# A change to a kernel

A Trainium2 kernel in Tile. Each change is traced through the code before it is run; then its result is given, and at the end why.

## The inputs

From the reference program:

~~~python
D_MODEL = 1024
BATCH = 1
SEQ = 1024
DEPTH = 1
N_MEM = 256
A_HEADS = 4
A_HEAD_DIM = 64
A_V_DIM = 2 * A_HEAD_DIM
B_GROUPS = ((128, 1), (512, 4), (2048, 16))
B_HEADS_PER_GROUP = 4
B_HEAD_DIM = 128
C_HEADS = 4
C_HEAD_DIM = 128
N_BRANCHES = 3
BRANCH_WIDTH = 512
D_FF = -(-8 * D_MODEL // (3 * 256)) * 256
Q_BLOCK = 128
EPS = 1e-6
ALIBI_MAX_BIAS = 8.0
A_QK_COLS = A_HEADS * 2 * A_HEAD_DIM
A_V_COLS = A_HEADS * A_V_DIM
B_COLS = len(B_GROUPS) * B_HEADS_PER_GROUP * B_HEAD_DIM
C_Q_COLS = C_HEADS * C_HEAD_DIM
IN_SIZES = (A_QK_COLS, A_QK_COLS, A_V_COLS, B_COLS, B_COLS, B_COLS, C_Q_COLS)
D_IN = sum(IN_SIZES)
kernel_name = 'gated_hybrid_diff_dilated_memory_block'
_drawn_inputs = setup_inputs
def setup_inputs(seed: int = 0) -> dict:
    key = jax.random.key(seed)
    ks = jax.random.split(key, 32)
    L = DEPTH
    def nrm(k, shape, fan_in):
        return jax.random.normal(k, shape, jnp.float32) * fan_in ** -0.5
    def gain(k, shape):
        return 1.0 + 0.02 * jax.random.normal(k, shape, jnp.float32)
    def small(k, shape, scale):
        return scale * jax.random.normal(k, shape, jnp.float32)
    return {
        'x': jax.random.normal(ks[0], (BATCH, SEQ, D_MODEL), jnp.float32),
        'mem': jax.random.normal(ks[1], (BATCH, N_MEM, D_MODEL), jnp.float32),
        'norm_mix': gain(ks[2], (L, D_MODEL)),
        'w_in': nrm(ks[3], (L, D_MODEL, D_IN), D_MODEL),
        'w_gate': nrm(ks[4], (L, D_MODEL, N_BRANCHES * D_MODEL), D_MODEL),
        'b_gate': small(ks[5], (L, N_BRANCHES * D_MODEL), 0.02),
        'a_q_norm': gain(ks[6], (L, A_HEAD_DIM)),
        'a_k_norm': gain(ks[7], (L, A_HEAD_DIM)),
        'a_lambda_q1': small(ks[8], (L, A_HEAD_DIM), 0.1),
        'a_lambda_k1': small(ks[9], (L, A_HEAD_DIM), 0.1),
        'a_lambda_q2': small(ks[10], (L, A_HEAD_DIM), 0.1),
        'a_lambda_k2': small(ks[11], (L, A_HEAD_DIM), 0.1),
        'a_subln': gain(ks[12], (L, A_V_DIM)),
        'b_q_norm': gain(ks[13], (L, B_HEAD_DIM)),
        'b_k_norm': gain(ks[14], (L, B_HEAD_DIM)),
        'mem_norm': gain(ks[15], (L, D_MODEL)),
        'w_mem_kv': nrm(ks[16], (L, D_MODEL, 2 * C_HEADS * C_HEAD_DIM), D_MODEL),
        'c_q_norm': gain(ks[17], (L, C_HEAD_DIM)),
        'c_k_norm': gain(ks[18], (L, C_HEAD_DIM)),
        'w_branch': nrm(ks[19], (L, N_BRANCHES, BRANCH_WIDTH, D_MODEL), BRANCH_WIDTH),
        'w_out': nrm(ks[20], (L, D_MODEL, D_MODEL), D_MODEL),
        'norm_ffn': gain(ks[21], (L, D_MODEL)),
        'w_ffn_gate': nrm(ks[22], (L, D_MODEL, D_FF), D_MODEL),
        'w_ffn_up': nrm(ks[23], (L, D_MODEL, D_FF), D_MODEL),
        'w_ffn_down': nrm(ks[24], (L, D_FF, D_MODEL), D_FF),
    }
def setup_inputs(seed=0):
    import zlib
    import numpy as np
    out = dict(_drawn_inputs(seed))
    spreads = {}
    factors = {'norm_mix': 3.427,
     'b_gate': 8.0,
     'a_q_norm': 6.006,
     'a_k_norm': 6.427,
     'a_lambda_k1': 8.0,
     'a_lambda_q2': 8.0,
     'a_subln': 6.875,
     'b_q_norm': 8.0,
     'b_k_norm': 8.0,
     'mem_norm': 8.0,
     'c_q_norm': 8.0,
     'c_k_norm': 8.0,
     'norm_ffn': 3.985}
    for name, (base, spread) in spreads.items():
        noise = np.random.default_rng([zlib.crc32(name.encode()), seed]).standard_normal(out[name].shape)
        drawn = base * np.exp(spread * noise) if base else spread * noise
        out[name] = __import__('jax').numpy.asarray(drawn.astype(out[name].dtype))
    for name, factor in factors.items():
        out[name] = (out[name] * factor).astype(out[name].dtype)
    return out
~~~

## The kernel

This version passes the check below. Parts that the changes do not touch are left out, as marked.

~~~python
import math
from contextlib import ExitStack
import concourse.bass as bass
import concourse.tile as tile
from concourse import mybir
from concourse.masks import make_identity
from concourse._compat import with_exitstack
F32 = mybir.dt.float32
F32R = mybir.dt.float32r
F16 = mybir.dt.float16
I32 = mybir.dt.int32
AF = mybir.ActivationFunctionType
ALU = mybir.AluOpType
AX = mybir.AxisListType
PSUM = bass.MemoryType.PSUM
DRAM = bass.MemoryType.DRAM
P = 128
D = 1024
T = 1024
KT = D // P
NMEM = 256
AH = 4
BH = 4
DFF = 2816
NF = DFF // P
EPS = 1e-6
LAMBDA_INIT = 0.8 - 0.6
BIG = 1e30
XN = 6
NATB = 2
A_PRE = 3
G_C0, G_C, G_A0, G_A, G_B0, G_B = 1, 0.25, 4, 0.5, 13, 0.65
SLOPE_A = [2.0 ** (-8.0 * (i + 1) / AH) for i in range(AH)]
SLOPE_B = [2.0 ** (-8.0 * (i + 1) / 12) for i in range(12)]
UNITS = ([(h, 4 + h) for h in range(4)] + [(8, 9), (10, 11)] + [(12 + n, 24 + n) for n in range(12)]
         + [(36 + h, 40 + h) for h in range(4)] + [(44, 45), (46, 47)])
U_AQK, U_AV, U_BQK, U_BV = 0, 4, 6, 18
PK_NMIX, PK_NMEM, PK_NFFN, PK_BG = 0, 8, 16, 24
PK_AQ, PK_AK, PK_SUB, PK_BQ, PK_BK, PK_CQ, PK_CK = range(48, 55)
PK_LAM = 56
PK_COLS = PK_LAM + 4 * 64
@with_exitstack
def hybrid_block_kernel(ctx: ExitStack, tc: tile.TileContext, x, xT, mem, w_ab, w_cq, w_kv,
                        w_gate, w_br, w_out, w_fg, w_fu, w_fd, pk_d, strip_d, bias0_d, bias1_d, bias2_d, out):
    nc = tc.nc
    def pool(name, bufs=1, space=None, stack=ctx):
        kw = {} if space is None else {"space": space}
        return stack.enter_context(tc.tile_pool(name=name, bufs=bufs, **kw))
    def rsqrt(tp, val, mean, shape, tag):
        v, y, t = (tp.tile(shape, F32, name=m) for m in (tag + "v", tag + "y", tag + "t"))
        nc.vector.tensor_scalar(out=v, in0=val, scalar1=mean, scalar2=EPS, op0=ALU.mult, op1=ALU.add)
        nc.vector.tensor_scalar(out=t.bitcast(I32), in0=v.bitcast(I32), scalar1=1, scalar2=None,
                                op0=ALU.logical_shift_right)
        nc.vector.tensor_scalar(out=y.bitcast(I32), in0=t.bitcast(I32), scalar1=-1, scalar2=0x5F3759DF,
                                op0=ALU.mult, op1=ALU.add)
        for _ in range(3):
            nc.vector.tensor_mul(t, y, y)
            nc.vector.scalar_tensor_tensor(out=t, in0=t, scalar=-0.5, in1=v, op0=ALU.mult, op1=ALU.mult)
            nc.vector.scalar_tensor_tensor(out=y, in0=t, scalar=1.5, in1=y, op0=ALU.add, op1=ALU.mult)
        return y
    def copy_r(dst, src):
        nc.sync.dma_start(out=dst.bitcast(F32), in_=src.bitcast(F32))
    def rsqrt2(tp, val, n, shape, names):
        z, t = (tp.tile(shape, F32, name=m) for m in names)
        nc.scalar.activation(t, val, AF.Ln, bias=cst[:, {64: 0, 128: 1, D: 3}[n]:][:, :1])
        nc.scalar.activation(z, t, AF.Exp, bias=cst[:, 2:3], scale=-0.5)
        nc.vector.tensor_mul(t, z, z)
        nc.vector.scalar_tensor_tensor(out=t, in0=val, scalar=n * EPS, in1=t, op0=ALU.add, op1=ALU.mult)
        nc.vector.scalar_tensor_tensor(out=z, in0=t, scalar=1.5, in1=z, op0=ALU.subtract, op1=ALU.mult, reverse0=True)
        return z
    nc.scalar.preload_act_table_set("natural_log_exp_and_others")
    dram = pool("dram", space=DRAM)
    spill = [dram.tile([P, 4, T], F32, name=f"spill{b}") for b in range(3)]
    const = pool("const")
    ident = const.tile([P, P], F32, name="ident")
    make_identity(nc, ident)
    pk = const.tile([P, PK_COLS], F32, name="pk")
    nc.sync.dma_start(out=pk, in_=pk_d)
    cst = const.tile([P, 4], F32, name="cst")
    for i, v in enumerate((64 * EPS, 128 * EPS, -0.5 * math.log(2.0), D * EPS)):
        nc.vector.memset(cst[:, i:i + 1], v)
    ones = const.tile([P, P], F32, name="ones")
    nc.vector.memset(ones, 1.0)
    gk = const.tile([P, 4], F32, name="gk")
    for i, (a, b, dh) in enumerate(((PK_AQ, PK_AK, 64), (PK_BQ, PK_BK, 128), (PK_CQ, PK_CK, 128))):
        nc.vector.scalar_tensor_tensor(out=gk[:, i:i + 1], in0=pk[:, a:a + 1], scalar=-2.0 * float(dh) ** 0.5,
                                       in1=pk[:, b:b + 1], op0=ALU.mult, op1=ALU.mult)
    nc.vector.tensor_scalar(out=gk[:, 3:4], in0=pk[:, PK_SUB:PK_SUB + 1], scalar1=(1.0 - LAMBDA_INIT) * 16.0,
                            scalar2=None, op0=ALU.mult)
    lams = const.tile([P, 4], F32, name="lams")
    nlam = lams[:, 3:4]
    wp = pool("wp")
    mmp = pool("mmp", 2, PSUM)
    def load_pieces(src, nk, cols):
        kp = 512 // cols
        pieces = []
        for k0 in range(0, nk, 2 * kp):
            kn = min(2 * kp, nk - k0)
            raw = wp.tile([P, 1024], F32, name="raw", bufs=3)[:, :kn * cols]
            nc.sync.dma_start(out=raw.rearrange("p (a b) -> p a b", b=cols), in_=src[:, k0:k0 + kn])
            for k1 in range(0, kn, kp):
                w = min(kp, kn - k1) * cols
                r = raw[:, k1 * cols:k1 * cols + w]
                wh = wp.tile([P, 512], F32R, name="wh", bufs=8)[:, :w]
                wl = wp.tile([P, 512], F32R, name="wl", bufs=8)[:, :w]
                nc.scalar.copy(wh, r)
                nc.gpsimd.tensor_sub(wl, r, wh.bitcast(F32))
                pieces.append((wh, wl))
        def at(k):
            i = (k % kp) * cols
            return [t[:, i:i + cols] for t in pieces[k // kp]]
        return at
    big = pool("big", 16)
    hT = [[big.tile([P, 2, 512], F32R, name="t4") for _ in range(KT)] for _ in range(2)]
    att = ctx.enter_context(ExitStack())
    spp = pool("spp", 3, PSUM, att)
    tpp = pool("tpp", 2, PSUM, att)
    opp = pool("opp", 1, PSUM, att)
    small = pool("small", 3, stack=att)
    def ps_tile(pl, name):
        return pl.tile([P, 512], F32, name=name)
    def project(lhs, pair, w):
        ps = ps_tile(mmp, "mm").rearrange("p (a b) -> p a b", a=2)
        for i in range(2):
            cols = slice((2 * pair + i) * P, (2 * pair + i + 1) * P)
            for kt in range(KT):
                wh, wl = w(kt)
                aH, aL = (lhs[kt][:, s, cols] for s in range(2))
                nc.tensor.matmul(ps[:, i], lhsT=aH, rhs=wh, start=kt == 0, stop=False)
                nc.tensor.matmul(ps[:, i], lhsT=aH, rhs=wl, start=False, stop=False)
                nc.tensor.matmul(ps[:, i], lhsT=aL, rhs=wh, start=False, stop=kt == KT - 1)
        return ps
    def product(ps, w, nk, rhs):
        for k in range(nk):
            wh, wl = w(k)
            rh, rl = rhs(k)
            nc.tensor.matmul(ps, lhsT=wh, rhs=rh, start=k == 0, stop=False)
            nc.tensor.matmul(ps, lhsT=wh, rhs=rl, start=False, stop=False)
            nc.tensor.matmul(ps, lhsT=wl, rhs=rh, start=False, stop=k == nk - 1)
        return ps
    def h_at(c):
        return lambda k: (hT[c][k][:, 0], hT[c][k][:, 1])
    def norm_rows(nat, n, width):
        nat = nat[:, :n]
        seg = 256 // width
        ss = small.tile([P, 16], F32, name="ss")[:, :n * seg]
        for i in range(0, n, 2):
            sq = natp.tile([P, 2, 256], F32, name="sq", bufs=1)
            nc.scalar.activation(sq, nat[:, i:i + 2], AF.Square)
            nc.vector.reduce_sum(ss[:, i * seg:(i + 2) * seg], sq.rearrange("p a (s b) -> p (a s) b", b=width), axis=AX.X)
        rs = rsqrt2(small, ss, width, [P, n * seg], [f"n{n * seg}{m}" for m in "zw"])
        v = nat.rearrange("p a (s b) -> p (a s) b", b=width)
        nc.gpsimd.tensor_mul(v, v, rs[:, :, None].broadcast_to([P, n * seg, width]))
    def rows(n):
        return natp.tile([P, 4, 256], F32, name="nat")[:, :n]
    def store(d, c, nat):
        nc.sync.dma_start(out=d[c], in_=nat)
    def load_rows(pl, d, c):
        nat = pl.tile([P, 4, 256], F32, name="nat", bufs=NATB)
        nc.sync.dma_start(out=nat, in_=d[c])
        return nat
    def transposes(blocks):
        tp = ps_tile(tpp, "tp")
        for i, b in enumerate(blocks):
            nc.tensor.transpose(out=tp[:, i * P:(i + 1) * P], in_=b, identity=ident)
        return tp
    proj = [dram.tile([2, P, 4, 256], F32, name=f"proj{u}") for u in range(len(UNITS))]
    proj_c = [dram.tile([2, P, 4, 256], F32, name=f"projc{u}") for u in range(2)]
    h12 = [dram.tile([P, 2, 512], F32, name=f"h12_{k}") for k in range(4)]
    vd = [dram.tile([16, 64, P], F32, name=f"vd{h}") for h in range(BH)]
# ... lines 171 to 173 left out
    ckT = kvp.tile([P, 4, NMEM], F32, name="ckT")
    cV = kvp.tile([P, 2, 512], F32, name="cV")
# ... lines 176 to 182 left out
    with ExitStack() as pst:
        tq = pool("tq", 12, stack=pst)
        if True:
            mT = []
            for k in range(KT // 2):
                t = tq.tile([P, 2, 512], F32R, name="t4")
                mT += [t[:, :, :NMEM], t[:, :, NMEM:]]
            def norm_transpose(src, ntile, pkcol, dst, xp):
                xs, ss = [], small.tile([P, 4], F32, name="pss")
                for i in range(ntile):
                    t = xp.tile([P, D], F32, name="xn", bufs=XN)
# ... lines 194 to 231 left out
        for k in range(4):
            nc.sync.dma_start(out=h12[k], in_=hT[1][k].bitcast(F32))
            full = []
            for i in range(2):
                full.append(lp.tile([P, 2, 512], F32, name="rawp", bufs=3))
# ... lines 237 to 240 left out
            ta, tb = (lp.tile([P, 2, 512], F32, name="ws", bufs=3) for _ in range(2))
# ... lines 242 to 246 left out
            for i, t in enumerate((t1, t2_, t3, t4_)):
                d = (big if i == 0 else tq).tile([P, 2, 512], F32R, name="t4")
# ... lines 249 to 252 left out
        def bank():
            turn[0] += 1
            pl, name = ((mmp, "mm"), (spp, "sp"), (spp, "sp"), (mmp, "mm"), (spp, "sp"), (opp, "op"))[turn[0] % 6]
            return ps_tile(pl, name).rearrange("p (a b) -> p a b", a=2)
        def project2(u):
            raws = []
            for i in range(4):
                pl, name = ((wp, "raw"), (lp, "rawp"))[i % 2]
                r = pl.tile([P, 1024], F32, name=name, bufs=3)
# ... lines 262 to 265 left out
            def put(src):
                ps = []
                for k in range(2):
                    wh = wp.tile([P, 512], F32R, name="wh", bufs=8)
                    wl = wp.tile([P, 512], F32R, name="wl", bufs=8)
                    r = src[:, k * 512:(k + 1) * 512]
                    nc.scalar.copy(wh, r)
                    nc.gpsimd.tensor_sub(wl, r, wh.bitcast(F32))
                    ps.append((wh, wl))
                return lambda k: [t[:, (k % 2) * 256:(k % 2 + 1) * 256] for t in ps[k // 2]]
            def prod(w, op):
                for j in range(2):
                    ps = bank()
                    for i in range(2):
                        cols = slice((2 * j + i) * P, (2 * j + i + 1) * P)
                        for k in range(4):
                            wh, wl = w(k)
                            aH, aL = (hops[op][k][:, s, cols] for s in range(2))
                            nc.tensor.matmul(ps[:, i], lhsT=aH, rhs=wh, start=k == 0, stop=False)
                            nc.tensor.matmul(ps[:, i], lhsT=aH, rhs=wl, start=False, stop=False)
                            nc.tensor.matmul(ps[:, i], lhsT=aL, rhs=wh, start=False, stop=k == 3)
                    yield slice(2 * j, 2 * j + 2), ps
            s1, s2 = (lp.tile([P, 1024], F32, name="ws", bufs=3) for _ in range(2))
            us = [wp.tile([P, 2, 256], F32, name="eg", bufs=2), lp.tile([P, 2, 256], F32, name="pu", bufs=2)]
            w = put(a11)
            nc.vector.tensor_add(s1, a21, a22)
            nc.vector.tensor_sub(s2, s1, a11)
            nc.vector.tensor_sub(a11, a11, a21)
            for j, ps in prod(w, "11"):
                nc.scalar.copy(us[j.start // 2], ps)
            c11 = rows(4)
            for j, ps in prod(put(a12), "21"):
                nc.vector.tensor_add(c11[:, j], ps, us[j.start // 2])
            yield 0, 0, c11
            w = put(s2)
            nc.vector.tensor_sub(s2, a12, s2)
            for j, ps in prod(w, "T2"):
                nc.vector.tensor_add(us[j.start // 2], ps, us[j.start // 2])
            c21 = rows(4)
            for j, ps in prod(put(a11), "T3"):
                nc.vector.tensor_add(c21[:, j], ps, us[j.start // 2])
            c12, c22 = rows(4), rows(4)
            for j, ps in prod(put(s1), "T1"):
                nc.vector.tensor_add(c12[:, j], ps, us[j.start // 2])
                nc.vector.tensor_add(c22[:, j], ps, c21[:, j])
            yield 1, 1, c22
            for j, ps in prod(put(s2), "22"):
                nc.vector.tensor_add(c12[:, j], ps, c12[:, j])
            yield 0, 1, c12
            for j, ps in prod(put(a22), "T4"):
                nc.vector.tensor_sub(c21[:, j], c21[:, j], ps)
            yield 1, 0, c21
        for u in (U_AV, *range(U_AQK, U_AQK + 4, 2), *range(U_BV, U_BV + 6, 2), *range(U_BQK, U_BQK + 12, 2)):
            for i, c, nat in project2(u):
                if u < U_AV:
                    norm_rows(nat, 4, 64)
                elif U_BQK <= u < U_BV:
                    norm_rows(nat, 4, 128)
                store(proj[u + i], c, nat)
                if U_BV <= u < U_BV + BH:
                    nc.sync.dma_start(out=vd[u + i - U_BV].rearrange("(n r) j e -> (r j) n e", r=2)[:, 4 * c:4 * c + 4],
                                      in_=nat[:, :, 0:P])
        for k in range(4):
            hT[1][k] = big.tile([P, 2, 512], F32R, name="t4")
            nc.sync.dma_start(out=hT[1][k].bitcast(F32), in_=h12[k])
    gates = {}
    gate_order = [*range(0, KT), *range(2 * KT, 3 * KT), *range(KT, 2 * KT)]
    def early_gate(n):
        w = load_pieces(w_gate[n], KT, P)
        gates[n] = dram.tile([P, T], F32, name=f"gate{n}")
        for c in range(2):
            g = wp.tile([P, 512], F32, name="eg", bufs=2)
            nc.scalar.copy(g, product(ps_tile(mmp, "mm"), w, KT, h_at(c)))
            nc.sync.dma_start(out=gates[n][:, c * 512:(c + 1) * 512], in_=g)
    def some_gates(share, after=None):
        with ExitStack() as s_:
            if after is not None:
                s_.enter_context(tc.issue_after(after.ins))
            while gate_order and 24 - len(gate_order) < share:
                early_gate(gate_order.pop(0))
    with ExitStack() as st:
        cp = pool("cp", stack=st)
        some_gates(G_C0)
        for u in range(2):
            qT = [cp.tile([P, T], F32, name="cqT", bufs=4) for _ in range(2)]
            for c in range(2):
                nat = load_rows(cp, proj_c[u], c)
                for hh in range(2):
                    nc.vector.tensor_copy(qT[hh][:, c * 512:(c + 1) * 512],
                                          transposes([nat[:, i, hh * P:(hh + 1) * P] for i in range(4)]))
            for hh in range(2):
                h = 2 * u + hh
                for c in range(2):
                    pT = cp.tile([P, 2, 512], F32, name="cpT", bufs=2)
                    for i in range(4):
                        sp = ps_tile(spp, "sp")[:, :NMEM]
                        n = 4 * c + i
                        last = nc.tensor.matmul(sp, lhsT=qT[hh][:, n * P:(n + 1) * P], rhs=ckT[:, h], start=True, stop=True)
                        nm = small.tile([P, 2], F32, name="cnm")
                        nc.vector.tensor_reduce(out=nm[:, 0:1], in_=sp, op=ALU.min, axis=AX.X)
                        pr = cp.tile([P, NMEM], F32, name="cpr", bufs=3)
                        nc.scalar.activation(pr, sp, AF.Exp, bias=nm[:, 0:1], scale=-1.0, accum_out=nm[:, 1:2])
                        rl = small.tile([P, 1], F32, name="crl")
                        nc.vector.reciprocal(rl, nm[:, 1:2])
                        nc.vector.tensor_scalar(out=pr, in0=pr, scalar1=rl, scalar2=None, op0=ALU.mult)
                        tp = transposes([pr[:, k * P:(k + 1) * P] for k in range(2)])[:, :256]
                        nc.scalar.copy(pT[:, :, i * P:(i + 1) * P], tp.rearrange("p (a b) -> p a b", a=2))
                    op = ps_tile(opp, "op")
                    for k in range(2):
                        nc.tensor.matmul(op, lhsT=cV[:, k, h * P:(h + 1) * P], rhs=pT[:, k], start=k == 0, stop=k == 1)
                    oc = cp.tile([P, 512], F32, name="oc", bufs=2)
                    nc.vector.tensor_copy(oc, op)
                    nc.sync.dma_start(out=spill[2][:, h, c * 512:(c + 1) * 512], in_=oc)
                    some_gates(G_C0 + (2 * h + c + 1) * G_C, last)
    kst.close()
    with ExitStack() as st:
        ap = pool("ap", stack=st)
        some_gates(G_A0, last)
        def values(h):
            v = ap.tile([P, 4, 256], F32, name="nat", bufs=NATB).rearrange("p a b -> p (a b)").rearrange("p (k e) -> p k e", k=KT)
            for r2 in range(2):
                for s0 in range(2):
                    vs = proj[U_AV + h // 2].rearrange("c p (a b) e -> p c a b e", a=2)[64 * s0:64 * s0 + 64, :, r2, :,
                                                                                      (h % 2) * P:(h % 2 + 1) * P]
                    vd_ = v[64 * r2:64 * r2 + 64].rearrange("p (b t c) e -> p c t b e", b=2, t=2)[:, :, s0]
                    for r1 in range(2):
                        nc.sync.dma_start(out=vd_[:, r1], in_=vs[:, r1])
            vH = ap.tile([P, KT, P], F32R, name="vH")
            vL = ap.tile([P, KT, P], F32R, name="vL")
            nc.scalar.copy(vH, v)
            nc.gpsimd.tensor_sub(vL, v, vH.bitcast(F32))
            return vH, vL
        def queries_keys(h):
            strip = ap.tile([P, 27 * 64], F16, name="strip", bufs=2)
            nc.sync.dma_start(out=strip, in_=strip_d[h])
            nats = []
            QS = [ap.tile([P, T], F32R, name="qs", bufs=3) for c in range(2)]
            KA = [ap.tile([P, T], F32R, name="ka", bufs=3) for c in range(2)]
            KB = [ap.tile([P, T], F32R, name="kb", bufs=3) for c in range(2)]
            for c in range(2):
                nat = load_rows(ap, proj[U_AQK + h], c)
                nats.append(nat)
                tp = transposes([nat[:, i, 0:P] for i in range(4)])
                qh = ap.tile([P, 512], F32R, name="sth", bufs=2)
                ql = ap.tile([P, 512], F32R, name="stl", bufs=2)
                nc.scalar.copy(qh, tp)
                nc.vector.tensor_sub(ql, tp, qh.bitcast(F32))
                cs = slice(c * 512, (c + 1) * 512)
                for m in range(2):
                    ms = slice(64 * m, 64 * m + 64)
                    copy_r(QS[m][0:64, cs], qh[ms])
                    copy_r(QS[m][64:128, cs], ql[ms])
            for hi in range(2):
                tp = ps_tile(tpp, "tp")
                tv = tp.rearrange("p (s r j) -> p s r j", s=2, r=4)
                for r in range(4):
                    nc.tensor.transpose(out=tv[:, :, r], in_=nats[r // 2][:, (2 * r + hi) % 4, P:2 * P], identity=ident)
                kh = ap.tile([P, 512], F32R, name="sth", bufs=2)
                kl = ap.tile([P, 512], F32R, name="stl", bufs=2)
                nc.scalar.activation(kh, tp, AF.Copy, scale=gk[:, 0:1])
                nc.vector.scalar_tensor_tensor(out=kl, in0=tp, scalar=gk[:, 0:1], in1=kh.bitcast(F32),
                                               op0=ALU.mult, op1=ALU.subtract)
                cs = slice(hi * 512, (hi + 1) * 512)
                for m in range(2):
                    ms = slice(64 * m, 64 * m + 64)
                    copy_r(KA[m][0:64, cs], kh[ms])
                    copy_r(KA[m][64:128, cs], kl[ms])
                    copy_r(KB[m][0:64, cs], kl[ms])
                    copy_r(KB[m][64:128, cs], kh[ms])
            return strip, QS, KA, KB
        qk = queries_keys(0)
        for h in range(AH):
            strip, QS, KA, KB = qk
            vH, vL = values(h)
            for pair in range(4):
                if pair == A_PRE and h < AH - 1:
                    qk = queries_keys(h + 1)
                pts = [[ap.tile([P, 4, 256], F32R, name="pt", bufs=4) for _ in "HL"] for _ in range(2)]
                for e in range(2):
                    n = 2 * pair + e
                    off = (11 - (8 * (n % 2) + n // 2)) * 64
                    pr, lc = [], small.tile([P, 2], F32, name="alc")
                    for m in range(2):
                        tt = ap.tile([P, T], F32, name="s4", bufs=4)
                        nm = small.tile([P, 2], F32, name="anm")
                        for ch in range(2):
                            sp = ps_tile(spp, "sp")
                            cs = slice(ch * 512, (ch + 1) * 512)
                            nc.tensor.matmul(sp, lhsT=QS[m][:, n * P:(n + 1) * P], rhs=KA[m][:, cs], start=True, stop=False)
                            last = nc.tensor.matmul(sp, lhsT=QS[m][:, n * P:(n + 1) * P], rhs=KB[m][:, cs], start=False, stop=True)
                            nc.vector.tensor_tensor_reduce(
                                out=tt[:, cs], in0=sp, in1=strip[:, off + ch * 512:off + (ch + 1) * 512],
                                op0=ALU.add, op1=ALU.min, scale=1.0,
                                scalar=BIG if ch == 0 else nm[:, 0:1], accum_out=nm[:, ch:ch + 1])
                        nc.scalar.activation(tt, tt, AF.Exp, bias=nm[:, 1:2], scale=-1.0, accum_out=lc[:, m:m + 1])
                        pr.append(tt)
                    rl = small.tile([P, 2], F32, name="arl")
                    nc.vector.reciprocal(rl, lc)
                    nc.vector.tensor_mul(rl[:, 1:2], rl[:, 1:2], nlam)
                    nc.gpsimd.tensor_mul(pr[1], pr[1], rl[:, 1:2].broadcast_to([P, T]))
                    nc.vector.scalar_tensor_tensor(out=pr[0], in0=pr[0], scalar=rl[:, 0:1], in1=pr[1],
                                                   op0=ALU.mult, op1=ALU.add)
                    for hf in range(2):
                        tp = ps_tile(tpp, "tp")
                        for k in range(4):
                            kk = hf * 4 + k
                            nc.tensor.transpose(out=tp[:, k * P:(k + 1) * P], in_=pr[0][:, kk * P:(kk + 1) * P], identity=ident)
                        tv = tp.rearrange("p (a b) -> p a b", a=4)
                        qs = slice(e * P, (e + 1) * P)
                        nc.scalar.copy(pts[hf][0][:, :, qs], tv)
                        nc.vector.tensor_sub(pts[hf][1][:, :, qs], tv, pts[hf][0][:, :, qs].bitcast(F32))
                op = ps_tile(opp, "op")[:, :256]
                for k in range(8):
                    vh, vl = vH[:, k], vL[:, k]
                    ph_, pl_ = (t[:, k % 4] for t in pts[k // 4])
                    nc.tensor.matmul(op, lhsT=vh, rhs=ph_, start=k == 0, stop=False)
                    nc.tensor.matmul(op, lhsT=vh, rhs=pl_, start=False, stop=False)
                    nc.tensor.matmul(op, lhsT=vl, rhs=ph_, start=False, stop=k == 7)
                u_ = ap.tile([P, 256], F32, name="au")
                sq = ap.tile([P, 256], F32, name="asq")
                nc.scalar.copy(u_, op)
                nc.scalar.activation(sq, op, AF.Square)
                ms_ = ps_tile(opp, "op")[:, :256]
                nc.tensor.matmul(ms_, lhsT=ones, rhs=sq, start=True, stop=True)
                y = rsqrt2(ap, ms_, P, [P, 256], ("subz", "subw"))
                nc.vector.scalar_tensor_tensor(out=u_, in0=u_, scalar=gk[:, 3:4], in1=y, op0=ALU.mult, op1=ALU.mult)
                nc.sync.dma_start(out=spill[0][:, h, pair * 256:(pair + 1) * 256], in_=u_)
                some_gates(G_A0 + (4 * h + pair + 1) * G_A, last)
    with ExitStack() as st:
        bp = pool("bp", stack=st)
        up = pool("up", stack=st)
        bias0 = bp.tile([P, 256], F32, name="bias0")
        bias1 = bp.tile([P, 512], F32, name="bias1")
        bias2 = bp.tile([P, 128], F32, name="bias2")
        for t, s in ((bias0, bias0_d), (bias1, bias1_d), (bias2, bias2_d)):
            nc.sync.dma_start(out=t, in_=s)
        biases = (bias0, bias1, bias2)
        some_gates(G_B0, last)
        def operands(h, g):
            slope = SLOPE_B[4 * g + h]
            bw = (256, 512, 128)[g]
            bias = bp.tile([P, 512], F32, name="bias", bufs=2)[:, :bw]
            nc.gpsimd.tensor_scalar(out=bias, in0=biases[g], scalar1=slope, scalar2=None, op0=ALU.mult)
            qT = bp.tile([P, T], F32, name="bqT", bufs=2)
            kT = bp.tile([P, T], F32, name="bkT", bufs=2)
            for c in range(2):
                cs = slice(c * 512, (c + 1) * 512)
                nat = load_rows(bp, proj[U_BQK + 4 * g + h], c)
                tp = transposes([nat[:, i, 0:P] for i in range(4)])
                if g == 0:
                    nc.scalar.copy(qT.rearrange("p (n r j) -> p r n j", n=8, r=16)[:, 8 * c:8 * c + 8],
                                   tp.rearrange("p (r n j) -> p r n j", r=8, n=8))
                else:
                    nc.scalar.copy(qT[:, cs], tp)
                tp = transposes([nat[:, i, P:2 * P] for i in range(4)])
                nc.scalar.activation(kT[:, cs], tp, AF.Copy, scale=gk[:, 1:2])
            if g == 0:
                vt = bp.tile([P, 9, P], F32, name="vc", bufs=2)
                nc.sync.dma_start(out=vt[0:64, 0], in_=vd[h][:, 0:4])
                for cc in range(1, 8):
                    nc.sync.dma_start(out=vt[:, cc], in_=vd[h][:, 8 * cc - 4:8 * cc + 4])
                nc.sync.dma_start(out=vt[0:64, 8], in_=vd[h][:, 60:64])
            else:
                vt = bp.tile([P, KT, P], F32, name="bvt", bufs=2)
                vu, vi = (U_BV + h, 1) if g == 1 else (U_BV + 4 + h // 2, h % 2)
                for c in range(2):
                    nc.sync.dma_start(out=vt[:, 4 * c:4 * c + 4], in_=proj[vu][c][:, :, vi * P:(vi + 1) * P])
            return bias, qT, kT, vt
        units = [(h, g) for h in range(BH) for g in range(3)]
        nxt = operands(*units[0])
        for h in range(BH):
            st_mc = bp.tile([P, 3, 2, 8], F32, name="mc", bufs=2)
            U = []
            for g in range(3):
                bias, qT, kT, vt = nxt
                if (h, g) != units[-1]:
                    nxt = operands(*units[3 * h + g + 1])
                u_ = up.tile([P, T], F32, name=f"u{g}", bufs=2)
                U.append(u_)
                nms, ls = st_mc[:, g, 0], st_mc[:, g, 1]
                if g == 0:
                    kv_ = kT.rearrange("p (r j) -> p r j", r=16)
                    b0 = bias.rearrange("p (r j) -> p r j", r=16)
                    for q4 in range(2):
                        op = ps_tile(opp, "op")
                        for i in range(4):
                            n = 4 * q4 + i
                            lo, hi = max(0, 8 * n - 4), min(64, 8 * n + 12)
                            w = hi - lo
                            o0 = lo - (8 * n - 4)
                            sp = ps_tile(spp, "sp")[:, :16 * w]
                            last = nc.tensor.matmul(sp, lhsT=qT[:, n * P:(n + 1) * P], rhs=kv_[:, :, lo:hi], start=True, stop=True)
                            tt = bp.tile([P, 256], F32, name="bt", bufs=3)[:, :16 * w]
                            nc.vector.tensor_tensor_reduce(
                                out=tt, in0=sp, in1=b0[:, :, o0:o0 + w], op0=ALU.add, op1=ALU.min,
                                scale=1.0, scalar=BIG, accum_out=nms[:, n:n + 1])
                            pr = bp.tile([P, 256], F32, name="bpr", bufs=3)
                            t3 = tt.rearrange("p (r j) -> p r j", r=16)
                            tp = ps_tile(tpp, "tp")
                            pT = bp.tile([P, 4, P], F32, name="bpT", bufs=3)
                            if w == 16:
                                nc.scalar.activation(pr.rearrange("p (f r j) -> p r f j", f=2, r=16),
                                                     tt.rearrange("p (r f j) -> p r f j", f=2, r=16),
                                                     AF.Exp, bias=nms[:, n:n + 1], scale=-1.0, accum_out=ls[:, n:n + 1])
                                parts = [(0, 128), (128, 128)]
                            else:
                                l2 = small.tile([P, 2], F32, name="bl2")
                                parts = [(0, 64), (64, 128)] if n == 0 else [(0, 128), (128, 64)]
                                j0 = 0
                                for k, (o, z) in enumerate(parts):
                                    zz = z // 16
                                    nc.scalar.activation(pr[:, o:o + z].rearrange("p (r j) -> p r j", r=16),
                                                         t3[:, :, j0:j0 + zz], AF.Exp, bias=nms[:, n:n + 1],
                                                         scale=-1.0, accum_out=l2[:, k:k + 1])
                                    j0 += zz
                                nc.vector.tensor_add(ls[:, n:n + 1], l2[:, 0:1], l2[:, 1:2])
                            for k, (o, z) in enumerate(parts):
                                nc.tensor.transpose(out=tp[:z, k * P:(k + 1) * P], in_=pr[:, o:o + z], identity=ident)
                            if w == 16:
                                nc.scalar.copy(pT[:, 0:2], tp[:, :256].rearrange("p (a b) -> p a b", a=2))
                            else:
                                for k, (o, z) in enumerate(parts):
                                    nc.scalar.copy(pT[:z, k], tp[:z, k * P:(k + 1) * P])
                            for k, (o, z) in enumerate(parts):
                                nc.tensor.matmul(op[:, i * P:(i + 1) * P], lhsT=vt[:z, n + k], rhs=pT[:z, k],
                                                 start=k == 0, stop=k == 1)
                        nc.vector.tensor_copy(
                            u_.rearrange("p (r n j) -> p n r j", r=16, n=8)[:, 4 * q4:4 * q4 + 4],
                            op.rearrange("p (n r j) -> p n r j", n=4, r=16))
                elif g == 1:
                    for q4 in range(2):
                        op = ps_tile(opp, "op")
                        for r2 in range(2):
                            r = 2 * q4 + r2
                            tp = ps_tile(tpp, "tp")
                            pT = bp.tile([P, 4, P], F32, name="bpT", bufs=3)
                            for hi in range(2):
                                n = 2 * r + hi
                                sp = ps_tile(spp, "sp")[:, :256]
                                last = nc.tensor.matmul(sp, lhsT=qT[:, n * P:(n + 1) * P], rhs=kT[:, r * 256:(r + 1) * 256],
                                                        start=True, stop=True)
                                tt = bp.tile([P, 256], F32, name="bt", bufs=3)
                                nc.vector.tensor_tensor_reduce(
                                    out=tt, in0=sp, in1=bias[:, hi * 256:(hi + 1) * 256], op0=ALU.add, op1=ALU.min,
                                    scale=1.0, scalar=BIG, accum_out=nms[:, n:n + 1])
                                pr = bp.tile([P, 256], F32, name="bpr", bufs=3)
                                nc.scalar.activation(pr, tt, AF.Exp, bias=nms[:, n:n + 1], scale=-1.0, accum_out=ls[:, n:n + 1])
                                for k in range(2):
                                    nc.tensor.transpose(out=tp[:, (2 * k + hi) * P:(2 * k + hi + 1) * P],
                                                        in_=pr[:, k * P:(k + 1) * P], identity=ident)
                            nc.scalar.copy(pT.rearrange("p a b -> p (a b)"), tp)
                            for k in range(2):
                                nc.tensor.matmul(op[:, r2 * 256:(r2 + 1) * 256], lhsT=vt[:, 2 * r + k],
                                                 rhs=pT[:, 2 * k:2 * k + 2], start=k == 0, stop=k == 1)
                        nc.vector.tensor_copy(u_[:, q4 * 512:(q4 + 1) * 512], op)
                else:
                    for q4 in range(2):
                        op = ps_tile(opp, "op")
                        tp = ps_tile(tpp, "tp")
                        pT = bp.tile([P, 4, P], F32, name="bpT", bufs=3)
                        sp = ps_tile(spp, "sp")
# ... lines 627 to 631 left out
                        for i in range(4):
                            n = 4 * q4 + i
                            ii = slice(i * P, (i + 1) * P)
                            tt = bp.tile([P, 256], F32, name="bt", bufs=3)[:, :P]
# ... lines 636 to 638 left out
                            pr = bp.tile([P, 256], F32, name="bpr", bufs=3)[:, :P]
# ... lines 640 to 647 left out
            tp = ps_tile(tpp, "tp")[:48, :P]
            nc.tensor.transpose(out=tp, in_=st_mc.rearrange("p a b c -> p (a b c)"), identity=ident)
            mr = bp.tile([48, P], F32, name="mr", bufs=1)
            nc.vector.tensor_copy(mr, tp)
            md = dram.tile([3, 2, T], F32, name="md", bufs=2)
# ... lines 653 to 656 left out
            mm_ = bp.tile([P, 3, 2, 8], F32, name="mm_", bufs=1)
            nc.sync.dma_start(out=mm_, in_=md.rearrange("g q (p i) -> p g q i", i=8))
            mn = bp.tile([P, 2, 8], F32, name="mn", bufs=1)
            nc.vector.tensor_tensor(out=mn[:, 0], in0=mm_[:, 0, 0], in1=mm_[:, 1, 0], op=ALU.min)
            nc.vector.tensor_tensor(out=mn[:, 0], in0=mn[:, 0], in1=mm_[:, 2, 0], op=ALU.min)
            eg = bp.tile([P, 3, 8], F32, name="eg", bufs=1)
            el = bp.tile([P, 3, 8], F32, name="el", bufs=1)
# ... lines 664 to 670 left out
            wd = dram.tile([3, T], F32, name="wd", bufs=2)
            nc.sync.dma_start(out=wd.rearrange("g (p i) -> p g i", i=8), in_=eg)
            W = up.tile([P, 3, T], F32, name="W", bufs=1)
# ... lines 674 to 686 left out
    def bank():
        turn[0] += 1
        return ps_tile(mmp, "mm") if turn[0] % 4 == 0 else ps_tile(pb, "pb")
    def t4(pl, dt=F32R):
        return pl.tile([P, 2, 512], dt, name="t4")
    def t2(name, bufs=1):
        return ev.tile([P, 512], F32, name=name, bufs=bufs)
    def split(dst, src, eng):
        nc.scalar.copy(dst[:, 0], src)
        eng.tensor_sub(dst[:, 1], src, dst[:, 0].bitcast(F32))
    CS = [slice(c * 512, (c + 1) * 512) for c in range(2)]
# ... lines 698 to 725 left out
    x1d = dram.tile([KT, P, T], F32, name="x1d")
    RIGHT = ("11", "21", "22", "T1", "T2", "T3", "T4")
    def right(pl, src, eng):
        t = t4(pl)
        split(t, src, eng)
        return t
    def sums(b11, b12, b21, b22):
        t1, t2_, t3, t4_ = (t2(f"s{i}") for i in range(4))
        nc.vector.tensor_sub(t1, b12, b11)
        nc.vector.tensor_sub(t3, b22, b12)
        nc.vector.tensor_sub(t2_, b22, t1)
        nc.vector.tensor_sub(t4_, t2_, b21)
        return t1, t2_, t3, t4_
    h2 = {r: [] for r in RIGHT}
    tc.keep_in_program_order(nc.scalar.preload_act_table_set("natural_log_exp_and_others"))
    for c in range(2):
        for d in range(KT):
# ... lines 743 to 753 left out
            nc.vector.tensor_scalar(out=x1[d][:, c], in0=x1[d][:, c], scalar1=pk[:, PK_NFFN + d:PK_NFFN + d + 1],
                                    scalar2=(2.0 * D) ** 0.5, op0=ALU.mult, op1=ALU.mult)
        rst = rsqrt2(ev, pss, D, [P, 512], ("s1", "s2"))
        for k in range(4):
            for d in (k, k + 4):
# ... lines 759 to 768 left out
    def left(srcs, nk):
        n = nk * P
        raws = []
        for i in range(2):
            raw = wp.tile([P, 1024], F32, name="raw", bufs=3)[:, :2 * n].rearrange("p (a b) -> p a b", a=2)
# ... lines 774 to 777 left out
        def put(name, src):
            wh = wp.tile([P, 512], F32R, name="wh", bufs=8)[:, :n]
            wl = wp.tile([P, 512], F32R, name="wl", bufs=8)[:, :n]
            nc.scalar.copy(wh, src)
            nc.gpsimd.tensor_sub(wl, src, wh.bitcast(F32))
            ws[name] = lambda k: (wh[:, k * P:(k + 1) * P], wl[:, k * P:(k + 1) * P])
        def comb(x, y, op):
            t = ev.tile([P, 512], F32, name="ws", bufs=4)[:, :n]
            nc.vector.tensor_tensor(out=t, in0=x, in1=y, op=op)
            return t
        s1 = comb(a21, a22, ALU.add)
        s2 = comb(s1, a11, ALU.subtract)
        s4 = comb(a12, s2, ALU.subtract)
# ... lines 791 to 795 left out
        def pr(a, b):
            return product(bank(), ws[a], nk, lambda k: (rs[b][k][:, 0], rs[b][k][:, 1]))
        def add(x, y, name, bufs=1, op=ALU.add):
            t = t2(name, bufs)
            nc.vector.tensor_tensor(out=t, in0=x, in1=y, op=op)
            return t
# ... lines 802 to 813 left out
    HF = NF // 2
    actd = [dram.tile([P, T], F32, name=f"act{f}") for f in range(NF)]
    for f in range(HF):
        def load(w):
            return lambda i, dst: nc.sync.dma_start(out=dst.rearrange("p a (k m) -> p (a k) m", m=P), in_=w[f + i * HF])
# ... lines 819 to 847 left out
            def load(i, dst):
                for j in range(2):
                    nc.sync.dma_start(out=dst[:, j].rearrange("p (k m) -> p k m", m=P),
                                      in_=w_fd[d + 4 * i][:, j * HF + f0:j * HF + f0 + nf])
# ... lines 852 to 858 left out
_INS = ["x", "xT", "mem", "w_ab", "w_cq", "w_kv", "w_gate", "w_br", "w_out", "w_fg", "w_fu", "w_fd",
        "pk", "strip", "bias0", "bias1", "bias2"]
def _layout(inputs):
# ... lines 862 to 864 left out
    def tok(v):
        return v.reshape(64, 4, 4, -1).transpose(2, 1, 0, 3).reshape(T, -1)
# ... lines 867 to 869 left out
    def kblocks(w, cols):
        k, n = w.shape
        return w.reshape(k // P, P, n // cols, cols).transpose(2, 1, 0, 3)
    w = kblocks(i["w_in"][0], P)
    def pairs(ps):
        return np.stack([np.concatenate([w[c] for c in u], axis=-1) for u in ps])
# ... lines 876 to 884 left out
    def cols(v):
        return v.reshape(-1, P).T
    lam = np.concatenate([i[n][0] for n in ("a_lambda_q1", "a_lambda_k1", "a_lambda_q2", "a_lambda_k2")])
    a["pk"] = np.concatenate([
        cols(i["norm_mix"][0]), cols(i["mem_norm"][0]), cols(i["norm_ffn"][0]), cols(i["b_gate"][0]),
        np.tile(i["a_q_norm"][0], 2)[:, None], np.tile(i["a_k_norm"][0], 2)[:, None], cols(i["a_subln"][0]),
        cols(i["b_q_norm"][0]), cols(i["b_k_norm"][0]), cols(i["c_q_norm"][0]), cols(i["c_k_norm"][0]),
        np.zeros((P, 1), np.float32), np.broadcast_to(lam, (P, 256))], axis=1)
# ... lines 893 to 896 left out
    def masked(dist, ok):
        return np.where(ok, dist, BIG).astype(np.float32)
# ... lines 899 to 909 left out
def kernel(**inputs):
# ... lines 911 to 914 left out
    args = [nc.dram_tensor(f"in_{n}", v.shape, mybir.dt.from_np(v.dtype), kind="ExternalInput").ap()
            for n, v in arrays.items()]
    args.append(nc.dram_tensor("out_0", (D, T), F32, kind="ExternalOutput").ap())
# ... lines 918 to 923 left out
~~~

## The check

Each version is built for the chip and then run in the instruction-level simulator with its race detector on. The run must end, and the outputs must be finite and agree with the reference within bounds. A version can fail by a data race, a semaphore race, a deadlock, NaN or inf, wrong values, a read of memory that it has not written, or a refusal by the build. The simulator fills memory that was never written with NaN and refuses most reads of bytes that still belong to an earlier tile. Tile gives a tile its slot at its first write; tiles of one tag take their slots in the order in which the code first writes them, while other ready work may be reordered; a deadlock over slots is found when the kernel is built.

## Change 1, to the kernel above

~~~diff
--- before.py
+++ after.py
@@ -28,7 +28,9 @@
 BIG = 1e30
 XN = 6
 NATB = 2
-A_PRE = 3
+A_PRE = 1
+QSB = 3
+STB = 1
 G_C0, G_C, G_A0, G_A, G_B0, G_B = 1, 0.25, 4, 0.5, 13, 0.65
 SLOPE_A = [2.0 ** (-8.0 * (i + 1) / AH) for i in range(AH)]
 SLOPE_B = [2.0 ** (-8.0 * (i + 1) / 12) for i in range(12)]
@@ -399,15 +401,15 @@
             strip = ap.tile([P, 27 * 64], F16, name="strip", bufs=2)
             nc.sync.dma_start(out=strip, in_=strip_d[h])
             nats = []
-            QS = [ap.tile([P, T], F32R, name="qs", bufs=3) for c in range(2)]
-            KA = [ap.tile([P, T], F32R, name="ka", bufs=3) for c in range(2)]
-            KB = [ap.tile([P, T], F32R, name="kb", bufs=3) for c in range(2)]
+            QS = [ap.tile([P, T], F32R, name="qs", bufs=QSB) for c in range(2)]
+            KA = [ap.tile([P, T], F32R, name="ka", bufs=4) for c in range(2)]
+            KB = [ap.tile([P, T], F32R, name="kb", bufs=4) for c in range(2)]
             for c in range(2):
                 nat = load_rows(ap, proj[U_AQK + h], c)
                 nats.append(nat)
                 tp = transposes([nat[:, i, 0:P] for i in range(4)])
-                qh = ap.tile([P, 512], F32R, name="sth", bufs=2)
-                ql = ap.tile([P, 512], F32R, name="stl", bufs=2)
+                qh = ap.tile([P, 512], F32R, name="sth", bufs=STB)
+                ql = ap.tile([P, 512], F32R, name="stl", bufs=STB)
                 nc.scalar.copy(qh, tp)
                 nc.vector.tensor_sub(ql, tp, qh.bitcast(F32))
                 cs = slice(c * 512, (c + 1) * 512)
@@ -420,8 +422,8 @@
                 tv = tp.rearrange("p (s r j) -> p s r j", s=2, r=4)
                 for r in range(4):
                     nc.tensor.transpose(out=tv[:, :, r], in_=nats[r // 2][:, (2 * r + hi) % 4, P:2 * P], identity=ident)
-                kh = ap.tile([P, 512], F32R, name="sth", bufs=2)
-                kl = ap.tile([P, 512], F32R, name="stl", bufs=2)
+                kh = ap.tile([P, 512], F32R, name="sth", bufs=STB)
+                kl = ap.tile([P, 512], F32R, name="stl", bufs=STB)
                 nc.scalar.activation(kh, tp, AF.Copy, scale=gk[:, 0:1])
                 nc.vector.scalar_tensor_tensor(out=kl, in0=tp, scalar=gk[:, 0:1], in1=kh.bitcast(F32),
                                                op0=ALU.mult, op1=ALU.subtract)
@@ -487,7 +489,7 @@
                 nc.scalar.activation(sq, op, AF.Square)
                 ms_ = ps_tile(opp, "op")[:, :256]
                 nc.tensor.matmul(ms_, lhsT=ones, rhs=sq, start=True, stop=True)
-                y = rsqrt2(ap, ms_, P, [P, 256], ("subz", "subw"))
+                y = rsqrt2(ap, ms_, P, [P, 256], ("subz", "asq"))
                 nc.vector.scalar_tensor_tensor(out=u_, in0=u_, scalar=gk[:, 3:4], in1=y, op0=ALU.mult, op1=ALU.mult)
                 nc.sync.dma_start(out=spill[0][:, h, pair * 256:(pair + 1) * 256], in_=u_)
                 some_gates(G_A0 + (4 * h + pair + 1) * G_A, last)
~~~

### Trace

1. The diff, hunk by hunk.
 - Constants: `A_PRE` 3 to 1 and new `QSB = 3`, `STB = 1`. `queries_keys(h + 1)` is now issued at pair 1.
 - `QS`: tag `qs` stays at 3 slots. `KA`, `KB`: tags `ka`, `kb` go from 3 to 4 slots.
 - `qh`, `ql`: tags `sth`, `stl` go from 2 slots to 1.
 - `kh`, `kl`: the same two tags, the same 1 slot.
 - `rsqrt2(... ("subz", "asq"))`: its scratch `t` moves from tag `subw` to tag `asq`, which `sq` already uses.

2. The `asq` sharing. Can `t` overwrite `sq` while it is needed? `sq` is [P, 256] F32, written by `nc.scalar.activation(sq, op, AF.Square)` and read only by `nc.tensor.matmul(ms_, lhsT=ones, rhs=sq, ...)`. In `rsqrt2`, `t` has the same shape and is first written by the `AF.Ln` activation, whose input `val` is `ms_`, the output of that matmul. The write of `t` therefore depends on the last read of `sq`, and one slot serves both in turn. The next pair's `sq` needs `t` released, and its last read is the `scalar_tensor_tensor` that writes `z`. That instruction needs only `t` and `z`. The returned `y` is `z` in `subz`, a different tag. This place closes.

3. Space. Per partition: `ka` and `kb` add 4 KiB each, `sth` and `stl` give back 2 KiB each, and `subw` gives back 1 KiB. The net growth is 3 KiB. The total for this phase cannot be formed from the printed lines, so no refusal follows from it.

4. `KA`, `KB` slots. Head 0 takes two of four and head 1 the other two, so writing head 1's keys needs no release from head 0. Head 2's keys, issued in head 1, reuse head 0's slots, whose last reads are in head 0's pair 3, earlier in the code. No wait on later code arises here.

5. `QS` slots. With three slots, head 0 holds slots 0 and 1. At head 0, pair 1, `queries_keys(1)` writes `QS[0]` into slot 2. `QS[1]` needs slot 0, which belongs to head 0's `QS[0]`. That tile's last read is the score matmul with `n = 7`, `m = 0`, in pair 3, later in the code than this write. So the copy `copy_r(QS[m][0:64, cs], qh[ms])` for `c = 0`, `m = 1` has to wait for pair 3. Can pairs 1 to 3 reach that matmul while the copy waits?

6. What the waiting copy holds. `qh` of `c = 0` occupies the only `sth` slot, and `ql` the only `stl` slot. Both are still to be read by the copies into `QS[1]`, so neither is released. The trip runs thus:
 - `c = 0`: `tp` takes `tpp` slot 0. `qh` and `ql` are written, so this `tp` is released.
 - `c = 1`: `tp` takes a `tpp` slot. `nc.scalar.copy(qh, tp)` needs `sth`, which is held. This `tp` stays unread.
 - `hi = 0`: `tp` takes the other `tpp` slot. `kh` needs `sth` after `c = 1`'s `qh`. This `tp` stays unread.
 - `hi = 1`: `tp` needs a third slot. `tpp` has 2, so its first transpose waits.
 
 Both `tpp` banks are now held until the `QS[1]` copy proceeds.

7. What pair 1 needs from `tpp`. Each `e` does `tp = ps_tile(tpp, "tp")` twice for transposes of `pr[0]`. These come after the call to `queries_keys(1)` in the code, and tiles of one tag are first written in code order, so they stand behind the waiting `hi = 1` tile. Reordering of other ready work does not let them overtake. Pair 1's transposes are therefore stopped, and with them the reads that release `pr[0]`.

8. Can the score matmuls run ahead to `n = 7` without any transposes? They write `sp` in `spp` (3 slots), and `tensor_tensor_reduce` moves each half into `tt`, tag `s4`, with 4 slots. From pair 1, call the tiles t1, t2 (n = 2), t3, t4 (n = 3), t5, t6 (n = 4), t7, t8 (n = 5).
 - t1 to t4 fill four slots. After the `scalar_tensor_tensor`, `pr[1]` (t2, t4) is released, while `pr[0]` (t1, t3) waits for the transposes.
 - t5 and t6 take the two free slots. t6 is released, t5 is held.
 - t7 takes that slot. t1, t3, t5, t7 are now held, and t8 has no slot.
 - The `sp` tiles for t8 fill two of three slots. The third goes to `n = 6`, `m = 0`, first half, and the next has none.
 
 The matmuls with `n = 7`, `m = 0` are never reached. Head 0's `QS[0]` is not released, and the copy of step 5 stays waiting. The cycle is closed: the `QS[1]` copy waits on pair 3, pair 3 on `s4` slots, those on pair 1's transposes, those on `tpp`, `tpp` on `qh` and `kh`, and those on the `QS[1]` copy.

9. Does the same count disagree with the passing constants? There `A_PRE = 3` puts the call at pair 3, and two `sth` slots let both `qh` tiles be written. `kh` of the two `hi` trips can still hold both `tpp` banks, but only the scores of n = 6 and n = 7 remain. These need exactly four `s4` slots, all obtainable once pair 2's already earlier-ordered transposes finish. `QS[0]` of the current head is then released, and the copy proceeds. The old schedule fits for that reason; from pair 1 there are eight more `tt` tiles than the four-slot run covers less the releases of `pr[1]`, so it does not.

10. Correction to the last count in step 9: from pair 1 to `n = 7` there are 12 `tt` tiles, against 4 with the call at pair 3. The stop at t8 in step 8 stands as computed.

11. The remaining tag, `nat`, has 2 slots. `values(0)` takes its tile before `queries_keys(1)` in the code, and it is released by `vH` and `vL`, so head 1's two `nat` loads get their slots. They stay held by the stopped key transposes, but no tile of pairs 1 to 3 needs `nat`. `strip` has 2 slots for two heads and is not a limit.

12. Weighing. The scratch sharing in `asq`, the key slots and the row tiles hold up; the space total is not formable, and its growth is small. The cycle through `qs`, `sth`, `tpp` and `s4` follows from slot counts and code order alone, on every schedule, at head 0's pair 1. It would be found when the kernel is built, before any value is computed. The forecast is a deadlock.

Verdict before the run: it deadlocks (chance of passing: 4 in 100).

### Result

The version deadlocked.

~~~text
DeadlockException: Deadlock detected!
Tile strip_9029 (needed by I-9030, InstDMACopy from kernel.py::402) is waiting for a slot of tag 'strip' (without tag= or offset=, a tile's tag is its name) of pool 'ap' (bufs=2); all of that tag's slots are held by strip_8018, strip_8298.
Tile nat_8821 (needed by I-8822, InstDMACopy from kernel.py::394) is waiting for a slot of tag 'nat' (without tag= or offset=, a tile's tag is its name) of pool 'ap' (bufs=2); all of that tag's slots are held by nat_8306, nat_8321.
Tile sth_8328 (needed by I-8330, InstTensorCopy from kernel.py::413) is waiting for a slot of tag 'sth' (without tag= or offset=, a tile's tag is its name) of pool 'ap' (bufs=1); all of that tag's slots are held by sth_8313.
Tile tp_8353 (needed by I-8354, InstMatmult from kernel.py::424) is waiting for a slot of tag 'tp' (without tag= or offset=, a tile's tag is its name) of pool 'tpp' (bufs=2); all of that tag's slots are held by tp_8323, tp_8336.
Tile qs_8301 (needed by I-8319, InstDMACopy from kernel.py::64) is waiting for a slot of tag 'qs' (without tag= or offset=, a tile's tag is its name) of pool 'ap' (bufs=3); all of that tag's slots are held by qs_8020, qs_8021, qs_8300.
Tile s4_8556 (needed by I-8561, InstCustomDveAnt from kernel.py::458) is waiting for a slot of tag 's4' (without tag= or offset=, a tile's tag is its name) of pool 'ap' (bufs=4); all of that tag's slots are held by s4_8375, s4_8417, s4_8503, s4_8545.
Tile sp_8704 (needed by I-8705, InstMatmult from kernel.py::456) is waiting for a slot of tag 'sp' (without tag= or offset=, a tile's tag is its name) of pool 'spp' (bufs=3); all of that tag's slots are held by sp_8558, sp_8562, sp_8700.
Tile wh_10426 (needed by I-10428, InstTensorCopy from kernel.py::108) is waiting for a slot of tag 'wh' (without tag= or offset=, a tile's tag is its name) of pool 'wp' (bufs=8); all of that tag's slots are held by wh_10090, wh_10094, wh_8964, wh_8968, wh_9359, wh_9363, wh_9695, wh_9699.
[cut]
~~~

## Trying a fix

Steps 5 to 8 of the trace found this fault: `qs_8301` waits at bufs=3, `sth_8328` behind `sth_8313`, and `tp_8353` behind `tp_8323` and `tp_8336`. A repair must delay only the query writes, since a fourth `qs` slot costs another 4 KiB.

~~~diff
--- before.py
+++ after.py
@@ -30,4 +30,5 @@
 NATB = 2
 A_PRE = 1
+Q_PRE = 3
 QSB = 3
 STB = 1
@@ -406,7 +407,7 @@
             KB = [ap.tile([P, T], F32R, name="kb", bufs=4) for c in range(2)]
             for c in range(2):
-                nat = load_rows(ap, proj[U_AQK + h], c)
-                nats.append(nat)
-                tp = transposes([nat[:, i, 0:P] for i in range(4)])
+                nats.append(load_rows(ap, proj[U_AQK + h], c))
+            def queries(c):
+                tp = transposes([nats[c][:, i, 0:P] for i in range(4)])
                 qh = ap.tile([P, 512], F32R, name="sth", bufs=STB)
                 ql = ap.tile([P, 512], F32R, name="stl", bufs=STB)
@@ -435,12 +436,17 @@
                     copy_r(KB[m][0:64, cs], kl[ms])
                     copy_r(KB[m][64:128, cs], kh[ms])
-            return strip, QS, KA, KB
+            return strip, QS, KA, KB, queries
         qk = queries_keys(0)
+        for c in range(2):
+            qk[4](c)
         for h in range(AH):
-            strip, QS, KA, KB = qk
+            strip, QS, KA, KB = qk[:4]
             vH, vL = values(h)
             for pair in range(4):
                 if pair == A_PRE and h < AH - 1:
                     qk = queries_keys(h + 1)
+                if pair == Q_PRE and h < AH - 1:
+                    for c in range(2):
+                        qk[4](c)
                 pts = [[ap.tile([P, 4, 256], F32R, name="pt", bufs=4) for _ in "HL"] for _ in range(2)]
                 for e in range(2):
~~~

Keys still start at pair 1, into free `ka` and `kb` slots. At pair 3 the second `qs` tile may wait, but then only the `c = 1` query transpose holds a `tpp` bank; the other serves the scores until `n = 7`. Both `nat` tiles stay held until then, before `values(h + 1)` needs one. The patch adds no space, though the change's own 3 KiB could still prove too much. Chance of passing: 83 in 100.

The patched version passed the check.

The run confirms the split schedule and the space total; no chip ran it. The patch cures the fault for the check. It keeps the key prefetch at pair 1 but gives up the early query prefetch, which returns to pair 3. In the try, "the other serves the scores" is inexact: the score matmuls write `sp` in `spp`, and the other `tpp` bank serves the transposes of `pr[0]`. "A repair must delay only the query writes" is unsupported: no space total is formed, so 4 KiB more is not shown to be too much, and a fourth `qs` slot was never run.

## Why change 1 failed

The rule comes from the statement of the check: a tile takes its slot at its first write, tiles of one tag in code order, and a cycle over slots stops the build.

In the kernel before the change, `A_PRE = 3` protected the same three `qs` slots: up to the read that frees one, only three `s4` tiles of pair 3 are needed, and there are four slots.

On a chip. The build stops while the instructions are being ordered, so no program exists and nothing reaches a chip.

The trace in hindsight. The forecast was right. Step 8 decided it: its stop at t8, with two `sp` tiles for t8 and one for n = 6, is what the message reports.

Step 9 is false in "These need exactly four `s4` slots": up to n = 7, m = 0 there are three tiles from pair 3 (n = 6 both, n = 7 first). Its "eight more `tt` tiles" is unclear through "less the releases of `pr[1]`", but eight is the difference between step 10's 12 and 4, which count through n = 7, m = 1; up to the deciding read it is 11 against 3, again eight.

The first result settles steps 5 to 8. Step 3's unformed space total is settled by the patched version, which keeps the same tiles and slot counts and passed.

To carry over. When a prefetch is moved earlier in a loop and one of its tags has fewer slots than two generations of tiles, count whether the work up to the read that frees the old slot fits in the slots that remain while the prefetch's blocked tiles hold a shared tag such as `tp`.
